# A change to a kernel

A Trainium2 kernel in Tile for eight cores. Each change is traced through the code before it is run; then its result is given, and at the end why.

## The inputs

From the reference program:

~~~python
D_MODEL = 1024
BATCH = 1
SEQ = 256
DEPTH = 2
GRID_W = 64
CTX_LEN = 256
CHUNK = 128
A_GROUP_DIM = 128
A_GROUPS = D_MODEL // A_GROUP_DIM
D_A = A_GROUPS * A_GROUP_DIM
R_HEADS = 4
R_QK_DIM = D_MODEL // 8
R_V_DIM = D_MODEL // 4
D_RQK = R_HEADS * R_QK_DIM
D_RV = R_HEADS * R_V_DIM
D_IN = 2 * D_A + 2 * D_RQK + 2 * D_RV + 2 * D_MODEL
KV_START = 2 * D_A + D_RQK
KV_END = KV_START + D_RQK + D_RV
ROPE_BASE = 10000.0
MOE_GROUPS = 4
EXPERTS_PER_GROUP = 8
N_EXPERTS = MOE_GROUPS * EXPERTS_PER_GROUP
TOP_K = 2
EXPERT_FF = D_MODEL // 2
MOE_BLOCK = 128
EPS = 1e-6
kernel_name = 'hybrid_sgu_retention_hmoe_dit'
_drawn_inputs = setup_float32
def setup_float32(seed: int = 0) -> dict:
    key = jax.random.key(0)
    ks = jax.random.split(key, 24)
    f32 = jnp.float32
    d = D_MODEL
    def nrm(k, shape, s):
        return jax.random.normal(k, shape, f32) * s
    base_logit = jnp.log(2.0 ** (5.0 + jnp.arange(R_HEADS, dtype=f32)) - 1.0)
    return {
        'x': nrm(ks[0], (BATCH, SEQ, d), 1.0),
        'c': nrm(ks[1], (BATCH, d), 1.0),
        'ctx': nrm(ks[2], (BATCH, CTX_LEN, d), 1.0),
        'c_ctx': nrm(ks[3], (d,), 1.0),
        'w_ada': nrm(ks[4], (DEPTH, d, 6 * d), 0.5 * d ** -0.5),
        'b_ada': nrm(ks[5], (DEPTH, 6 * d), 0.02),
        'g_mix': 1.0 + nrm(ks[6], (DEPTH, d), 0.02),
        'g_ffn': 1.0 + nrm(ks[7], (DEPTH, d), 0.02),
        'w_in': nrm(ks[8], (DEPTH, d, D_IN), d ** -0.5),
        'w_s': nrm(ks[9], (DEPTH, A_GROUPS, CHUNK, CHUNK), CHUNK ** -0.5),
        'b_s': 1.0 + nrm(ks[10], (DEPTH, A_GROUPS, CHUNK), 0.02),
        'g_sgu': 1.0 + nrm(ks[11], (DEPTH, D_A), 0.02),
        'decay_logit': base_logit + nrm(ks[12], (DEPTH, 2, R_HEADS), 0.1),
        'w_pa': nrm(ks[13], (DEPTH, D_A, d), D_A ** -0.5),
        'w_pb': nrm(ks[14], (DEPTH, D_RV, d), D_RV ** -0.5),
        'w_out': nrm(ks[15], (DEPTH, d, d), d ** -0.5),
        'w_group': nrm(ks[16], (DEPTH, d, MOE_GROUPS), d ** -0.5),
        'b_group': nrm(ks[17], (DEPTH, MOE_GROUPS), 0.01),
        'w_erouter': nrm(ks[18], (DEPTH, d, N_EXPERTS), d ** -0.5),
        'b_erouter': nrm(ks[19], (DEPTH, N_EXPERTS), 0.01),
        'w1': nrm(ks[20], (DEPTH, N_EXPERTS, d, EXPERT_FF), d ** -0.5),
        'w3': nrm(ks[21], (DEPTH, N_EXPERTS, d, EXPERT_FF), d ** -0.5),
        'w2': nrm(ks[22], (DEPTH, N_EXPERTS, EXPERT_FF, d), EXPERT_FF ** -0.5),
        'g_final': 1.0 + nrm(ks[23], (d,), 0.02),
    }
def setup_float32(seed=0):
    import zlib
    import numpy as np
    out = dict(_drawn_inputs(seed))
    spreads = {}
    factors = {'g_mix': 4.774,
     'g_ffn': 3.173,
     'b_s': 5.356,
     'g_sgu': 8.0,
     'b_group': 8.0,
     'b_erouter': 6.847,
     'g_final': 2.905}
    for name, (base, spread) in spreads.items():
        noise = np.random.default_rng([zlib.crc32(name.encode()), seed]).standard_normal(out[name].shape)
        drawn = base * np.exp(spread * noise) if base else spread * noise
        out[name] = jnp.asarray(drawn.astype(out[name].dtype))
    for name, factor in factors.items():
        out[name] = (out[name] * factor).astype(out[name].dtype)
    return out
def setup_inputs():
    return {k: jnp.asarray(v).astype(jnp.bfloat16) for k, v in setup_float32(0).items()}
~~~

## The kernel

This version passes the check below. Parts that the changes do not touch are left out, as marked.

~~~python
import numpy as np
from concourse import mybir
import concourse.bass as bass
from concourse.kernels.custom_comms import mesh
F32 = mybir.dt.float32
F16 = mybir.dt.float16
BF = mybir.dt.bfloat16
I32 = mybir.dt.int32
AF = mybir.ActivationFunctionType
OP = mybir.AluOpType
AX = mybir.AxisListType
E = mybir.EngineType
# ... lines 13 to 15 left out
CAP = 64
EPS = 1e-6
# ... lines 18 to 26 left out
def _tables():
# ... lines 28 to 30 left out
    rot = np.stack([np.repeat(np.cos(ang), 2, 1).T, np.repeat(np.sin(ang), 2, 1).T], 1).astype(np.float32)
# ... lines 32 to 47 left out
    return dict(rot=rot.astype(np.float16), ex=ex.astype(np.float16), c16=c16, eye=eye)
# ... lines 49 to 51 left out
def _kernel(tc, ins, outs):
    nc = tc.nc
    V, S, P, T = nc.vector, nc.scalar, nc.gpsimd, nc.tensor
    pid = nc.partition_id()
    hv = pid // 2
    jv = pid % 2
    tabs = {k: nc.inline_tensor(v, name="tab_" + k) for k, v in _tables().items()}
    wq = []
    def after(i, first):
        tc.add_manual_dep(i.ins, first.ins.name, mybir.DependencyInfo(mybir.DependencyClass.Sync, mybir.DependencyReason.DATA), reason="order")
# ... lines 62 to 77 left out
    def gather8(dst, src, pat="R p f -> S p R f", aux=False):
        mesh.tile_mesh_allgather_device(tc, dst, src, pat, replica_groups=G8, stream=stream(aux))
    cp = tc.sbuf_pool(name="consts", bufs=1)
# ... lines 81 to 83 left out
    xp = tc.sbuf_pool(name="xch", bufs=3)
    pp = tc.psum_pool(name="ps", bufs=8)
    with cp as cp, wp as wp, ep as ep, ap_ as ac, xp as xp, pp as pp:
        def psum(dt=F32):
            return pp.tile([128, 512 if dt == F32 else 1024], dt, name="ps" if dt == F32 else "psh", tag="ps")
# ... lines 89 to 91 left out
        def rsqrt_act(a):
            S.activation(a, a, AF.Sqrt, scale=1.0 / 1024, bias=epst[:, 0:1])
            V.reciprocal(a, a)
        def warm(src, k):
            pw = psum()
            w = src.shape[-1]
            for i in range(k):
                T.matmul(pw[:, :w], lhsT=src[:, 0:128], rhs=src, start=True, stop=True)
        rows = lambda ap: ap.rearrange("(a p) -> a p", p=128)
        vecA = cp.tile([16, 128], BF, name="vecA")
        S.dma_start(out=vecA[0:8, :], in_=rows(ins["c"][0]))
        S.dma_start(out=vecA[8:16, :], in_=rows(ins["c_ctx"][:]))
        dlb = cp.tile([128, 4], BF, name="dlb")
        S.dma_start(out=dlb[:], in_=ins["decay_logit"][:].rearrange("l d o -> (l d o)").partition_broadcast(128))
        wad0 = ac.tile([128, 8, 256], BF, name="wad0", tag="t4b")
        adv = ins["w_ada"].rearrange("l (k p) c -> l p k c", p=128)
        xin = xp.tile([128, 2, 2, 1024], BF, name="xin", tag="x8")
        for j in range(2):
            nc.sync.dma_start(out=xin[:, 0, j, :], in_=ins["x"][0, j * 128:j * 128 + 128, :])
        for i in range(2):
            nc.sync.dma_start(out=wad0[:, 4 * i:4 * i + 4, :], in_=adv[0][:, 4 * i:4 * i + 4, bass.ds(pid * 256, 256)])
        for j in range(2):
            nc.sync.dma_start(out=xin[:, 1, j, :], in_=ins["ctx"][0, j * 128:j * 128 + 128, :])
        NB = 14
# ... lines 116 to 124 stand in the diff
        ident, swp, tri, ones16 = (c16[:, i, :] for i in range(4))
        vecC = cp.tile([7, 128], BF, name="vecC")
        def load_win(l, names, behind=None):
            win = ins["w_in"][l].rearrange("(k p) c -> p k c", p=128)
            w = {}
            for nm in names:
                if nm in ("w_pa", "w_pb", "w_out"):
                    width, src = 128, ins[nm][l].rearrange("(k p) c -> p k c", p=128)
                else:
                    off, width, idx = {"u": (0, 256, hv), "va": (1024, 256, hv), "q": (2048, 128, hv), "k": (2560, 128, hv), "v": (3072, 256, hv),
                                       "gr": (4096, 256, hv), "ga": (5120, 128, pid), "gb": (6144, 128, pid)}[nm]
                    src = win[:, :, bass.ds(idx * width + off, width)]
                t = wp.tile([128, 8, width], BF, name="w_" + nm, tag="w_" + nm)
                for q in range(2):
                    wdma(t[:, 4 * q:4 * q + 4, :], src[:, 4 * q:4 * q + 4, :], behind=behind)
                w[nm] = t
            return w
        def load_expert(l, e, with_w2=True):
            w1 = ep.tile([128, 8, 512], BF, name="w1", tag="w1", bufs=4)
            w3 = ep.tile([128, 8, 512], BF, name="w3", tag="w3", bufs=4)
            for t, nm in ((w1, "w1"), (w3, "w3")):
                src = ins[nm][l, e].rearrange("(k p) c -> p k c", p=128)
# ... lines 147 to 159 left out
        rot = cp.tile([128, 2, 256], F16, name="rot")
        rotq = cp.tile([128, 2, 128], F16, name="rotq")
# ... lines 162 to 165 left out
        wts = load_win(0, NAMES1[:2])
# ... lines 167 to 180 left out
        ones32 = cp.tile([128, 128], F32, name="ones32")
# ... lines 182 to 184 left out
        mhalf = cp.tile([128, 4], F32, name="mhalf")
# ... lines 186 to 190 left out
        identb = cp.tile([128, 128], BF, name="identb")
# ... lines 192 to 201 left out
        def square(ty):
            S.activation(junk[0][:], xin[:, ty, 0], AF.Square, accum_out=xs[:, ty, 0:1])
            V.tensor_tensor_reduce(out=junk[1][:], in0=xin[:, ty, 1], in1=xin[:, ty, 1], scale=1.0, scalar=0.0, op0=OP.mult, op1=OP.add, accum_out=xs[:, ty, 1:2])
# ... lines 205 to 210 left out
        def transp(ty):
            for kh in range(2):
                px = psum(F16)
                for k in range(4):
                    for j in range(2):
                        T.transpose(px[:, (2 * k + j) * 128:(2 * k + j + 1) * 128], xn[:, ty, j, (4 * kh + k) * 128:(4 * kh + k + 1) * 128], ident)
                pxs.append(px)
        marks = []
        def modulate(ty):
            for k in (0, 4, 1, 5, 2, 6, 3, 7):
                src = pxs[2 * ty + k // 4][:, k % 4 * 256:k % 4 * 256 + 256]
                if k >= 4:
                    S.activation(hT[:, ty, k, :], src, AF.Identity, scale=A1f[:, k, ty:ty + 1], bias=shf[:, k, ty:ty + 1])
                else:
                    i = V.tensor_scalar(out=hT[:, ty, k, :], in0=src, scalar1=A1f[:, k, ty:ty + 1], scalar2=shf[:, k, ty:ty + 1], op0=OP.mult, op1=OP.add)
                    marks.append(i)
# ... lines 227 to 233 stand in the diff
        S.activation(th[:], vA[:], AF.Tanh, scale=0.5)
        V.tensor_scalar(out=th[:], in0=th[:], scalar1=0.5, scalar2=0.5, op0=OP.mult, op1=OP.add)
        V.tensor_tensor(out=cs[:].rearrange("p a b -> p (a b)"), in0=th[:], in1=vA[:], op=OP.mult)
        pm = psum()
        for i in range(2):
            for k in range(8):
                T.matmul(pm[:, 2 * i:2 * i + 2], lhsT=wad0[:, k, i * 128:(i + 1) * 128], rhs=cs[:, :, k], start=(k == 0), stop=(k == 7))
        dec = cp.tile([128, 2, 4, 128], F16, name="dec")
        dl = cp.tile([128, 4], F32, name="dl")
        t4 = cp.tile([128, 4], F32, name="t4")
        V.scalar_tensor_tensor(out=t4[:], in0=dlb[:], scalar=-1.0, in1=dlb[:], op0=OP.mult, op1=OP.min)
        V.tensor_scalar(out=dl[:], in0=dlb[:], scalar1=0.0, scalar2=None, op0=OP.min)
        S.activation(t4[:], t4[:], AF.Exp)
        square(0)
        rstd(0)
        mine0 = cp.tile([128, 4], F32, name="mine0a")
        V.tensor_copy(mine0[:], pm[:, 0:4])
        mf = cp.tile([128, 8, 4], F32, name="mods0a")
        gather8(mf[:], mine0[:])
        square(1)
# ... lines 254 to 266 stand in the diff
        bc8 = lambda o: vd[:, o:o + 8].unsqueeze(2).to_broadcast([128, 8, 2])
        V.tensor_tensor(out=A1f[:], in0=mfv[:, 1], in1=bc8(8), op=OP.add)
        V.scalar_tensor_tensor(out=A1f[:], in0=A1f[:], scalar=1.0, in1=bc8(16), op0=OP.add, op1=OP.mult)
        V.tensor_tensor(out=shf[:], in0=mfv[:, 0], in1=bc8(0), op=OP.add)
        norm(1)
        V.tensor_sub(dl[:], dl[:], t4[:])
        transp(1)
# ... lines 274 to 276 left out
        pxx = psum(BF)
        xobs = []
        def own_block():
            xob = ac.tile([128, 2, 2, 128], BF, name="xob", tag="mT")
            V.tensor_copy(xob[:].rearrange("p t j k -> p (t j) k"), xin[:].rearrange("p t j d -> p (t j) d")[:, :, bass.ds(pid * 128, 128)])
            return xob
        def own_x(xob):
            for t in range(4):
                T.transpose(pxx[:, t * 128:(t + 1) * 128], xob[:, t // 2, t % 2, :], identb[:])
            V.tensor_copy(xT[:].rearrange("p t j k -> p (t j k)"), pxx[:, :512])
        dtmp = {}
        def decay_a(l):
            ta = ac.tile([128, 4, 2, 128], F32, name="ta", tag="t4b")
# ... lines 290 to 310 left out
        def adaln(l, tiles):
# ... lines 312 to 318 left out
            mods = cp.tile([128, 8, 12], F32, name=f"mods{l}")
# ... lines 320 to 322 left out
        def own_mods(l, full, s0):
            o = own[l]
            V.tensor_tensor(out=o[:, s0:6], in0=full[:, :, bass.ds(pid, 1), :].rearrange("p s o c -> p (s o) c"),
                            in1=vc[:, 6 * l + s0:6 * l + 6].unsqueeze(2).to_broadcast([128, 6 - s0, 2]), op=OP.add)
            if s0 == 0:
                V.tensor_scalar(out=A1[:], in0=o[:, 1], scalar1=1.0, scalar2=vc[:, 12 + l:13 + l], op0=OP.add, op1=OP.mult)
        def prep_a(l):
# ... lines 330 to 340 left out
            for ty in range(nt):
# ... lines 342 to 345 left out
                T.matmul(pcb[:, 128 + ty * 128:256 + ty * 128], lhsT=ones32[:], rhs=dg[:], start=True, stop=True)
# ... lines 347 to 349 left out
            gather8(cba[:, :nt * 36], cbs[:, :nt * 36], "R p f -> S (R p) f", aux=True)
            V.tensor_copy(B2b[:, :nt], pcb[:, 128:128 + nt * 128].rearrange("p (t e) -> p t e", t=nt))
            lay[l].update(A2=A2, gt1h=gt1h, wrA=wrA, B2b=B2b, cba=cba)
        def prep_b(l):
# ... lines 354 to 356 left out
            T.matmul(pcs[:, :nt * 36], lhsT=ones32[0:8, :], rhs=lay[l]["cba"][:, :nt * 36], start=True, stop=True)
            for lo, n, src in ((0, 4, slice(0, 4)), (4, 8, bass.ds(hv * 8 + 4, 8))):
                V.tensor_tensor(out=cB[:, :nt, lo:lo + n], in0=pcs[:, :nt * 36].rearrange("p (t e) -> p t e", t=nt)[:, :, src], in1=brb[:, l, src].unsqueeze(1).to_broadcast([128, nt, n]), op=OP.add)
            lay[l]["cB"] = cB
        def layer(l, hT, wts, experts, hook):
            nt = 2 if l == 0 else 1
            n = nt * 128
            M = 2 * n
            NT = 2 * nt
            h_tile = lambda k, j, ty: hT[:, ty, k, j * 128:j * 128 + 128]
            h_all = lambda k: hT[:, :nt, k, :].rearrange("p t (j m) -> p j t m", j=2)
            def x8(nm):
# ... lines 369 to 456 stand in the diff
                for i, (a, t) in enumerate(src):
                    T.matmul(po[:, ty * 256:ty * 256 + 256], lhsT=sc[:, a, :], rhs=v16[:, t, :], start=(i == 0), stop=(i == len(src) - 1))
# ... lines 459 to 481 stand in the diff
                for b in range(2):
# ... lines 483 to 494 stand in the diff
                                       scalar=vc[:, 16 + 2 * l + b:17 + 2 * l + b], in1=bsb[:, 2 * l + b, :].unsqueeze(1).to_broadcast([128, nt, 128]), op0=OP.mult, op1=OP.add)
            ya = ac.tile([128, 512], F16, name="ya", tag="ya")
# ... lines 497 to 503 stand in the diff
                    T.transpose(pot[:, b * n + ty * 128:b * n + ty * 128 + 128], on[:, ty, b * 128:(b + 1) * 128], ident)
            yb = ac.tile([128, 512], F16, name="yb", tag="yb")
            V.scalar_tensor_tensor(out=yb[:, :M], in0=gr[:, :M], scalar=0.5, in1=pot[:, :M], op0=OP.mult, op1=OP.mult)
            ybA = x8("ybA")
            gather8(ybA, yb[:, :M])
# ... lines 509 to 517 stand in the diff
                p_ = psum()
                for k in range(8):
                    T.matmul(p_[:, :M].rearrange("p (j m) -> p j m", j=2), lhsT=wts[nm][:, k, :], rhs=yA[:, k - k % 2:k - k % 2 + 2, (k % 2) * n:(k % 2) * n + n], start=(k == 0), stop=(k == 7))
                V.scalar_tensor_tensor(out=tm[:, ab, :M], in0=sg[:, ab, :M], scalar=1.0, in1=p_[:, :M], op0=OP.add, op1=OP.mult)
            mT = ac.tile([128, 512], F16, name="mT", tag="mT")
            V.tensor_tensor(out=mT[:, :M], in0=tm[:, 0, :M], in1=tm[:, 1, :M], op=OP.add)
            mA = x8("mA")
            gather8(mA, mT[:, :M])
            hook("merged")
            warm(mT[:, :M], 4 * (2 // nt))
# ... lines 528 to 530 left out
            for k in range(8):
                T.matmul(pout[:, :M], lhsT=wts["w_out"][:, k, :], rhs=mA[:, k, :], start=(k == 0), stop=(k == 7))
            for ty in range(nt):
                V.scalar_tensor_tensor(out=xT[:, ty], in0=pout[:, :M].rearrange("p (j t k) -> p j t k", j=2, t=nt)[:, :, ty, :], scalar=d["gt1h"][:, ty:ty + 1], in1=xT[:, ty], op0=OP.mult, op1=OP.add)
            sq = ac.tile([128, 2, 2, 128], BF, name="sq", tag="t2a")
            S.activation(sq[:, :nt], xT[:, :nt], AF.Square)
# ... lines 537 to 552 left out
            tiny = ac.tile([128, 1], F32, name="tiny", tag="tiny")
# ... lines 554 to 613 left out
            pgs = small("pgs", NT)
# ... lines 615 to 634 left out
            for hh in range(4):
                pg_ = psum()
# ... lines 637 to 647 left out
            def up(e, xe=None):
# ... lines 649 to 656 left out
                ta = ac.tile([128, 256], F32, name="ea", tag="ea", bufs=2)
                S.activation(ta[:], p1[:, 0:256], AF.Tanh, scale=0.5)
                V.scalar_tensor_tensor(out=ta[:], in0=ta[:], scalar=1.0, in1=p1[:, 0:256], op0=OP.add, op1=OP.mult)
                at = ac.tile([128, 4, CAP], F16, name="at", tag="at", bufs=2)
# ... lines 661 to 671 left out
            for pr in range(2):
                pc = psum(F16)
# ... lines 674 to 685 left out
            for db in range(8):
                pc = psum()
# ... lines 688 to 690 left out
            def further(e, pmo):
# ... lines 692 to 695 left out
                pg_ = psum()
# ... lines 697 to 702 left out
                pc = psum(F16)
                for t in range(NT):
                    T.transpose(pc[0:CAP, t * 128:(t + 1) * 128], oo[:, t], ident)
                S.copy(cw[0:CAP, 0, :M], pc[0:CAP, :M])
                for hf in range(2):
# ... lines 708 to 710 left out
                    (S.copy if hf == 0 else V.tensor_copy)(y16[0:CAP, 0, hf * 512:(hf + 1) * 512], py[0:CAP, :])
                for db in range(8):
                    pc = psum()
                    T.matmul(pc[:, :M], lhsT=y16[0:CAP, 0, db * 128:(db + 1) * 128], rhs=cw[0:CAP, 0, :M], start=True, stop=True)
                    V.tensor_tensor(out=as_[:, db, :], in0=as_[:, db, :], in1=pc[:, :M], op=OP.add)
# ... lines 716 to 718 left out
                    with tc.If(cnt[e] > CAP):
                        V.tensor_copy(pmo[:], pm_[:, :, e])
                        further(e, pmo)
                        with tc.If(cnt[e] > 2 * CAP):
                            with tc.For_i(0, (cnt[e] - (CAP + 1)) // CAP):
                                further(e, pmo)
# ... lines 725 to 734 stand in the diff
            sq = ac.tile([128, 2, 2, 128], BF, name="sq", tag="t2a")
            S.activation(sq[:, :nt], xT[:, :nt], AF.Square)
            tiny = ac.tile([128, 1], F32, name="tiny", tag="tiny")
            S.activation(tiny[:], ones32[:, 0:1], AF.Sqrt)
            pr = psum()
            for t in range(2 * nt):
                T.matmul(pr[:, t:t + 1], lhsT=sq[:, t % nt, t // nt, :], rhs=onesb[:], start=True, stop=True)
            col = ac.tile([128, 4], F32, name="sscol", tag="sscol")
            V.tensor_copy(col[:, :2 * nt], pr[:, :2 * nt])
            call = ac.tile([128, 8, 4], F32, name="ssall", tag="ssall")
            gather8(call[:, :, :2 * nt], col[:, :2 * nt])
            mid()
            rs = ac.tile([128, 4], F32, name="ssr", tag="ssr")
            V.tensor_reduce(out=rs[:, :2 * nt], in_=call[:, :, :2 * nt].rearrange("p r f -> p f r"), axis=AX.X, op=OP.add)
# ... lines 749 to 755 stand in the diff
                wts.update(load_win(0, NAMES1[4:]))
                for q in range(4):
                    wdma(adr0[:, 2 * q:2 * q + 2, :], adv[0][:, 2 * q:2 * q + 2, bass.ds(pid * 512 + 2048, 512)])
                wts.update(load_win(0, NAMES2))
                pre0.extend([load_expert(0, 0), load_expert(0, 1)])
            elif at == "rotary":
                V.tensor_copy(rotq[:], rot[:, :, bass.ds(jv * 128, 128)])
                decay_b(0)
                xobs.append(own_block())
            elif at == "consts":
                late_constants()
            elif at == "proj":
                own_x(xobs[0])
                mods[0] = adaln(0, [adr0[:, k] for k in range(8)])
                decay_a(1)
                decay_b(1)
            elif at == "merged":
                own_mods(0, mods[0], 2)
                prep_a(0)
            elif at == "stats":
                prep_b(0)
                pre0.extend([load_expert(0, 2), load_expert(0, 3)])
            elif at == "expert" and x == 0:
                for nm, ks, width in (("ga", (0,), 1024), ("gb", (1,), 1024), ("w_pa", (2,), 1024), ("w_pb", (3,), 1024), ("w_out", (4,), 1024), ("gr", (5, 6), 2048), ("u", (7,), 2048)):
                    t = wp.tile([128, width], BF, name="adr1", tag="w_" + nm)
                    for i, k in enumerate(ks):
                        wdma(t[:, i * 768:(i + 1) * 768], adv[1][:, k, bass.ds(pid * 768, 768)])
                        adr1.append(t[:, i * 768:(i + 1) * 768])
                wts1.update(load_win(1, NAMES1[:4]))
            elif at == "combined":
                mods[1] = adaln(1, adr1)
                pace[0] = 3
                wts1.update(load_win(1, NAMES1[4:] + NAMES2))
                pace[0] = 3
# ... lines 790 to 851 stand in the diff
            V.tensor_scalar(out=of[:], in0=xT[:, 0], scalar1=vc[:, 20:21], scalar2=None, op0=OP.mult)
            for j in range(2):
                T.transpose(pf[:, j * 128:(j + 1) * 128], of[:, j], eye32[:])
        rsf = ss_cols(1, out_tokens)
        ob = ac.tile([128, 2, 128], BF, name="ob", tag="hs")
        for j in range(2):
            V.tensor_scalar(out=ob[:, j], in0=pf[:, j * 128:(j + 1) * 128], scalar1=rsf[:, j:j + 1], scalar2=None, op0=OP.mult)
        oall = xp.tile([128, 2, 1024], BF, name="oall", tag="x8")
        gather8(oall[:], ob[:], "R p j c -> S p j (R c)")
        for j in range(2):
            (nc.sync if j == 0 else S).dma_start(out=outs[0][0, j * 128:(j + 1) * 128, :], in_=oall[:, j, :])
~~~

## The check

Each version is built for the chip and then run in the instruction-level simulator with its race detector on. The run must end, and the outputs must be finite and agree with the reference within bounds. A version can fail by a data race, a semaphore race, a deadlock, NaN or inf, wrong values, a read of memory that it has not written, or a refusal by the build. The simulator fills memory that was never written with NaN and refuses most reads of bytes that still belong to an earlier tile. Tile gives a tile its slot at its first write; tiles of one tag take their slots in the order in which the code first writes them, while other ready work may be reordered; a deadlock over slots is found when the kernel is built.

## Change 1, to the kernel above

~~~diff
--- before.py
+++ after.py
@@ -116,9 +116,10 @@
         vecB = cp.tile([NB, 128], BF, name="vecB")
         c16 = cp.tile([128, 4, 128], F16, name="c16")
         P.dma_start(out=c16[:], in_=tabs["c16"][:])
-        vecD = cp.tile([24, 128], BF, name="vecD")
+        vecD = cp.tile([32, 128], BF, name="vecD")
         P.dma_start(out=vecD[0:16, :], in_=rows(ins["b_ada"][0, 0:2048]))
         P.dma_start(out=vecD[16:24, :], in_=rows(ins["g_mix"][0]))
+        P.dma_start(out=vecD[24:32, :], in_=rows(ins["b_ada"][1, 0:1024]))
         for l in range(2):
             P.dma_start(out=vecB[6 * l:6 * l + 6, :], in_=ins["b_ada"][l].rearrange("(s d p) -> s d p", d=8, p=128)[:, bass.ds(pid, 1), :].rearrange("s o p -> (s o) p"))
         P.dma_start(out=vecB[12:14, :], in_=ins["g_mix"][:, bass.ds(pid * 128, 128)])
@@ -227,7 +228,7 @@
         own = [cp.tile([128, 6, 2], F32, name=f"own{l}") for l in range(2)]
         A1 = cp.tile([128, 2], F32, name="A1")
         vc = cp.tile([128, 24], F32, name="vc")
-        vd = cp.tile([128, 24], F32, name="vd")
+        vd = cp.tile([128, 32], F32, name="vd")
         xn = xp.tile([128, 2, 2, 1024], F16, name="xn", tag="x8")
         hT = xp.tile([128, 2, 8, 256], F16, name="hT", tag="x8")
         pxs = []
@@ -254,13 +255,13 @@
         S.activation(t4[:], t4[:], AF.Ln, bias=1.0)
         S.activation(tiny0[:], ones32[:, 0:1], AF.Tanh)
         pvb = psum(BF)
-        T.transpose(pvb[:, 0:24], vecD[:], identb[:24, :24])
-        T.transpose(pvb[:, 24:24 + NB], vecB[:], identb[:NB, :NB])
+        T.transpose(pvb[:, 0:32], vecD[:], identb[:32, :32])
+        T.transpose(pvb[:, 32:32 + NB], vecB[:], identb[:NB, :NB])
         norm(0)
         rstd(1)
         transp(0)
-        V.tensor_copy(vd[:], pvb[:, 0:24])
-        V.tensor_copy(vc[:, 0:NB], pvb[:, 24:24 + NB])
+        V.tensor_copy(vd[:], pvb[:, 0:32])
+        V.tensor_copy(vc[:, 0:NB], pvb[:, 32:32 + NB])
         mfv = mf[:].rearrange("p r f -> p (r f)").rearrange("p (s d c) -> p s d c", s=2, c=2)
         shf = cp.tile([128, 8, 2], F32, name="shf")
         A1f = cp.tile([128, 8, 2], F32, name="A1f")
@@ -369,88 +370,177 @@
                 t = xp.tile([128, 8, 512], F16, name=nm, tag="x8")
                 return t[:].rearrange("p r f -> p (r f)")[:, :8 * M].rearrange("p (r f) -> p r f", r=8)
             kT = ac.tile([128, 2, 2, 128], F16, name="kT", tag="kT")
-            def keys(ty):
-                pk = psum()
-                for k in range(8):
-                    T.matmul(pk[:, :256], lhsT=wts["k"][:, k, :], rhs=hT[:, ty, k, :], start=(k == 0), stop=(k == 7))
-                (V.tensor_copy if ty == 0 else S.copy)(kT[:, :, ty, :], pk[:, :256].rearrange("p (j m) -> p j m", j=2))
-            ho = ac.tile([128, 2, 8, 128], F16, name="ho", tag="t4a")
-            def own_tokens(ty):
-                V.tensor_copy(ho[:, ty], hT[:, ty].rearrange("p k (j m) -> p k j m", j=2)[:, :, bass.ds(jv, 1), :].rearrange("p k o m -> p k (o m)"))
-            hook("start")
-            keys(0)
-            own_tokens(0)
-            if l == 0:
-                keys(1)
-                own_tokens(1)
             qT = ac.tile([128, 256], F16, name="qT", tag="qT")
-            pq = psum()
-            for k in range(8):
-                T.matmul(pq[:, :n], lhsT=wts["q"][:, k, :], rhs=ho[:, :nt, k, :], start=(k == 0), stop=(k == 7))
-            V.tensor_copy(qT[:, :n], pq[:, :n])
             rt = ac.tile([128, 384], F32, name="rt", tag="t2a")
             rt2 = ac.tile([128, 384], F32, name="rt2", tag="t2b")
-            hook("rotary")
-            V.tensor_tensor(out=rt2[:, 0:256].rearrange("p (a b) -> p a b", a=2), in0=kT[:, :, 0, :], in1=rot[:, 0, :].rearrange("p (a b) -> p a b", a=2), op=OP.mult)
-            V.tensor_tensor(out=rt2[:, 256:384], in0=qT[:, 0:128], in1=rotq[:, 0, :], op=OP.mult)
             vg = ac.tile([128, 2, 256], F32, name="vg", tag="t2c")
             st = ac.tile([128, 2, 2], F32, name="st", tag="st")
-            pva = psum()
-            for ty in range(nt):
-                for k in range(8):
-                    T.matmul(pva[:, ty * 256:ty * 256 + 256], lhsT=ho[:, ty, k, :], rhs=wts["va"][:, k, :], start=(k == 0), stop=(k == 7))
-            for ty in range(nt):
-                S.activation(vg[:, ty], pva[:, ty * 256:ty * 256 + 256], AF.Gelu_apprx_tanh, accum_out=st[:, ty, 0:1])
             sqv = ac.tile([128, 256], F32, name="sqv", tag="sqv")
-            for ty in range(nt):
-                S.activation(sqv[:], vg[:, ty], AF.Square, accum_out=st[:, ty, 1:2])
             sta = ac.tile([128, 8, 4], F32, name="sta", tag="sta")
-            gather8(sta[:, :, :2 * nt], st[:, :nt].rearrange("p a b -> p (a b)"))
-            psw = psum()
-            T.matmul(psw[:, 0:256], lhsT=swp, rhs=kT[:, :, 0, :], start=True, stop=True)
-            T.matmul(psw[:, 256:384], lhsT=swp, rhs=qT[:, 0:128], start=True, stop=True)
-            V.tensor_tensor(out=rt[:, 0:256], in0=psw[:, 0:256], in1=rot[:, 1, :], op=OP.mult)
-            V.tensor_tensor(out=rt[:, 256:384], in0=psw[:, 256:384], in1=rotq[:, 1, :], op=OP.mult)
-            V.tensor_tensor(out=kT[:, :, 0, :], in0=rt[:, 0:256].rearrange("p (a b) -> p a b", a=2), in1=rt2[:, 0:256].rearrange("p (a b) -> p a b", a=2), op=OP.add)
-            V.tensor_tensor(out=qT[:, 0:128], in0=rt[:, 256:384], in1=rt2[:, 256:384], op=OP.add)
+            uT = ac.tile([128, 512], F16, name="uT", tag="uT")
+            v16 = ac.tile([128, 4, 256], F16, name="v16", tag="t2d")
+            sc = ac.tile([128, 6, 128], F16, name="sc", tag="sc")
+            mu = ac.tile([128, 2, 2], F32, name="mu", tag="mu")
+            m2 = ac.tile([128, 2], F32, name="m2", tag="m2")
+            vn = ac.tile([128, 2, 256], F16, name="vn", tag="vn")
+            ho = ac.tile([128, 2, 8, 128], F16, name="ho", tag="t4a") if l == 0 else None
+            def gelu_stats(pva):
+                for ty in range(nt):
+                    S.activation(vg[:, ty], pva[:, ty * 256:ty * 256 + 256], AF.Gelu_apprx_tanh, accum_out=st[:, ty, 0:1])
+                for ty in range(nt):
+                    S.activation(sqv[:], vg[:, ty], AF.Square, accum_out=st[:, ty, 1:2])
+                gather8(sta[:, :, :2 * nt], st[:, :nt].rearrange("p a b -> p (a b)"))
+            def rotary_a():
+                V.tensor_tensor(out=rt2[:, 0:256].rearrange("p (a b) -> p a b", a=2), in0=kT[:, :, 0, :], in1=rot[:, 0, :].rearrange("p (a b) -> p a b", a=2), op=OP.mult)
+                V.tensor_tensor(out=rt2[:, 256:384], in0=qT[:, 0:128], in1=rotq[:, 0, :], op=OP.mult)
+            def rotary_b():
+                psw = psum()
+                T.matmul(psw[:, 0:256], lhsT=swp, rhs=kT[:, :, 0, :], start=True, stop=True)
+                T.matmul(psw[:, 256:384], lhsT=swp, rhs=qT[:, 0:128], start=True, stop=True)
+                V.tensor_tensor(out=rt[:, 0:256], in0=psw[:, 0:256], in1=rot[:, 1, :], op=OP.mult)
+                V.tensor_tensor(out=rt[:, 256:384], in0=psw[:, 256:384], in1=rotq[:, 1, :], op=OP.mult)
+                V.tensor_tensor(out=kT[:, :, 0, :], in0=rt[:, 0:256].rearrange("p (a b) -> p a b", a=2), in1=rt2[:, 0:256].rearrange("p (a b) -> p a b", a=2), op=OP.add)
+                V.tensor_tensor(out=qT[:, 0:128], in0=rt[:, 256:384], in1=rt2[:, 256:384], op=OP.add)
+            def scores():
+                psc = psum()
+                for t in range(4):
+                    T.matmul(psc[:, t * 128:(t + 1) * 128], lhsT=kT[:, t // 2, t % 2, :], rhs=qT[:, 0:128], start=True, stop=True)
+                V.tensor_tensor(out=sc[:, 0:4, :].rearrange("p a b -> p (a b)"), in0=psc[:, :512], in1=dec[:, l].rearrange("p a b -> p (a b)"), op=OP.mult)
+            def va_stats():
+                V.tensor_reduce(out=mu[:, :nt], in_=sta[:, :, :2 * nt].rearrange("p (h j) (t s) -> p j t s h", j=2, s=2)[:, bass.ds(jv, 1)].rearrange("p o t s h -> p (o t) s h"), axis=AX.X, op=OP.add)
+                V.tensor_scalar(out=mu[:, :nt], in0=mu[:, :nt], scalar1=1.0 / 1024, scalar2=None, op0=OP.mult)
+                V.tensor_tensor(out=m2[:, :nt], in0=mu[:, :nt, 0], in1=mu[:, :nt, 0], op=OP.mult)
+                V.tensor_tensor(out=mu[:, :nt, 1], in0=mu[:, :nt, 1], in1=m2[:, :nt], op=OP.subtract)
+                V.tensor_scalar(out=mu[:, :nt, 1], in0=mu[:, :nt, 1], scalar1=0.0, scalar2=EPS, op0=OP.max, op1=OP.add)
+                P.tensor_tensor(out=mu[:, :nt, 1], in0=mu[:, :nt, 1], in1=mhalf[:, :nt], op=OP.pow)
+            def gate_a():
+                for ty in range(nt):
+                    V.tensor_scalar(out=vn[:, ty], in0=vg[:, ty], scalar1=mu[:, ty, 0:1], scalar2=mu[:, ty, 1:2], op0=OP.subtract, op1=OP.mult)
             def projT(nm):
                 p_ = psum()
                 for b in range(2):
                     for k in range(8):
                         T.matmul(p_[:, b * n:(b + 1) * n], lhsT=wts[nm][:, k, b * 128:(b + 1) * 128], rhs=ho[:, :nt, k, :], start=(k == 0), stop=(k == 7))
                 return p_[:, :M]
-            uT = ac.tile([128, 512], F16, name="uT", tag="uT")
-            if l == 1:
-                keys(1)
-                S.activation(uT[:, :M], projT("u"), AF.Gelu_apprx_tanh)
-            v16 = ac.tile([128, 4, 256], F16, name="v16", tag="t2d")
-            sc = ac.tile([128, 6, 128], F16, name="sc", tag="sc")
-            def values(j):
-                pvv = psum()
+            def front0():
+                def keys(ty):
+                    pk = psum()
+                    for k in range(8):
+                        T.matmul(pk[:, :256], lhsT=wts["k"][:, k, :], rhs=hT[:, ty, k, :], start=(k == 0), stop=(k == 7))
+                    (V.tensor_copy if ty == 0 else S.copy)(kT[:, :, ty, :], pk[:, :256].rearrange("p (j m) -> p j m", j=2))
+                def own_tokens(ty):
+                    V.tensor_copy(ho[:, ty], hT[:, ty].rearrange("p k (j m) -> p k j m", j=2)[:, :, bass.ds(jv, 1), :].rearrange("p k o m -> p k (o m)"))
+                def values(j):
+                    pvv = psum()
+                    for ty in range(2):
+                        for k in range(8):
+                            T.matmul(pvv[:, ty * 256:ty * 256 + 256], lhsT=h_tile(k, j, ty), rhs=wts["v"][:, k, :], start=(k == 0), stop=(k == 7))
+                    S.copy(v16[:, 2 * j:2 * j + 2, :].rearrange("p a b -> p (a b)"), pvv[:, :512])
                 for ty in range(2):
+                    keys(ty)
+                    own_tokens(ty)
+                pq = psum()
+                for k in range(8):
+                    T.matmul(pq[:, :n], lhsT=wts["q"][:, k, :], rhs=ho[:, :nt, k, :], start=(k == 0), stop=(k == 7))
+                V.tensor_copy(qT[:, :n], pq[:, :n])
+                hook("rotary")
+                rotary_a()
+                pva = psum()
+                for ty in range(nt):
                     for k in range(8):
-                        T.matmul(pvv[:, ty * 256:ty * 256 + 256], lhsT=h_tile(k, j, ty), rhs=wts["v"][:, k, :], start=(k == 0), stop=(k == 7))
-                S.copy(v16[:, 2 * j:2 * j + 2, :].rearrange("p a b -> p (a b)"), pvv[:, :512])
-            values(0)
-            psc = psum()
-            for t in range(4):
-                T.matmul(psc[:, t * 128:(t + 1) * 128], lhsT=kT[:, t // 2, t % 2, :], rhs=qT[:, 0:128], start=True, stop=True)
-            V.tensor_tensor(out=sc[:, 0:4, :].rearrange("p a b -> p (a b)"), in0=psc[:, :512], in1=dec[:, l].rearrange("p a b -> p (a b)"), op=OP.mult)
-            if nt == 2:
+                        T.matmul(pva[:, ty * 256:ty * 256 + 256], lhsT=ho[:, ty, k, :], rhs=wts["va"][:, k, :], start=(k == 0), stop=(k == 7))
+                gelu_stats(pva)
+                rotary_b()
+                values(0)
+                scores()
                 psc2 = psum()
                 for j in range(2):
                     T.matmul(psc2[:, j * 128:(j + 1) * 128], lhsT=kT[:, j, 1, :], rhs=qT[:, 128:256], start=True, stop=True)
                 V.tensor_tensor(out=sc[:, 4:6, :], in0=psc2[:, :256].rearrange("p (a b) -> p a b", a=2), in1=dec[:, l].rearrange("p (j t) i -> p j t i", t=2)[:, :, 0, :], op=OP.mult)
-            values(1)
-            hook("consts")
-            mu = ac.tile([128, 2, 2], F32, name="mu", tag="mu")
-            V.tensor_reduce(out=mu[:, :nt], in_=sta[:, :, :2 * nt].rearrange("p (h j) (t s) -> p j t s h", j=2, s=2)[:, bass.ds(jv, 1)].rearrange("p o t s h -> p (o t) s h"), axis=AX.X, op=OP.add)
-            V.tensor_scalar(out=mu[:, :nt], in0=mu[:, :nt], scalar1=1.0 / 1024, scalar2=None, op0=OP.mult)
-            m2 = ac.tile([128, 2], F32, name="m2", tag="m2")
-            V.tensor_tensor(out=m2[:, :nt], in0=mu[:, :nt, 0], in1=mu[:, :nt, 0], op=OP.mult)
-            V.tensor_tensor(out=mu[:, :nt, 1], in0=mu[:, :nt, 1], in1=m2[:, :nt], op=OP.subtract)
-            V.tensor_scalar(out=mu[:, :nt, 1], in0=mu[:, :nt, 1], scalar1=0.0, scalar2=EPS, op0=OP.max, op1=OP.add)
-            P.tensor_tensor(out=mu[:, :nt, 1], in0=mu[:, :nt, 1], in1=mhalf[:, :nt], op=OP.pow)
+                values(1)
+                hook("consts")
+                va_stats()
+            def front1():
+                ho1 = ac.tile([128, 8, 130], F16, name="ho1", tag="t4a")
+                V.tensor_copy(ho1[:, :, 128:129], d1["sh"][:, :, 0:1])
+                V.tensor_copy(ho1[:, :, 0:128], hT[:, 0, :, 0:256].rearrange("p k (j m) -> p k j m", j=2)[:, :, bass.ds(jv, 1), :].rearrange("p k o m -> p k (o m)"))
+                def keys(ty):
+                    pk = psum()
+                    for k in range(8):
+                        T.matmul(pk[:, :257], lhsT=wts["k"][:, k, :], rhs=hT[:, ty, k, 0:257], start=(k == 0), stop=(k == 7))
+                    return pk
+                def keys_out(ty, pk):
+                    tk = ac.tile([128, 256], F32, name="tk", tag="ea", bufs=2)
+                    V.tensor_tensor(out=tk[:], in0=pk[:, 0:256], in1=rb[:, ty], op=OP.mult)
+                    V.tensor_copy(kb[:, ty:ty + 1], pk[:, 256:257])
+                    o = kT[:, :, ty, :]
+                    i = tk[:].rearrange("p (j m) -> p j m", j=2)
+                    if ty == 0:
+                        V.tensor_scalar(out=o, in0=i, scalar1=kb[:, 0:1], scalar2=None, op0=OP.add)
+                    else:
+                        S.activation(o, i, AF.Identity, bias=kb[:, 1:2])
+                def values(ty):
+                    pvv = psum()
+                    for j in range(2):
+                        for k in range(8):
+                            T.matmul(pvv[:, j * 256:j * 256 + 256], lhsT=hT[:, ty, k, j * 128:j * 128 + 128], rhs=wts["v"][:, k, :], start=(k == 0), stop=(k == 7))
+                    return pvv
+                def values_out(ty, pvv):
+                    for j in range(2):
+                        V.scalar_tensor_tensor(out=v16[:, 2 * j + ty, :], in0=pvv[:, j * 256:j * 256 + 256], scalar=rs1[:, 2 * ty + j:2 * ty + j + 1], in1=bt[:, 1 + ty], op0=OP.mult, op1=OP.add)
+                kb = ac.tile([128, 8], F32, name="kb", tag="kb")
+                rso = ac.tile([128, 1], F32, name="rso", tag="rso")
+                pk = keys(0)
+                pva = psum()
+                for k in range(8):
+                    T.matmul(pva[:, 0:256], lhsT=ho1[:, k, 0:128], rhs=wts["va"][:, k, :], start=(k == 0), stop=(k == 7))
+                pq = psum()
+                for k in range(8):
+                    T.matmul(pq[:, :129], lhsT=wts["q"][:, k, :], rhs=ho1[:, k, 0:129], start=(k == 0), stop=(k == 7))
+                hook("scales")
+                V.tensor_copy(rso[:], rs1[:, bass.ds(jv, 1)])
+                vaN = ac.tile([128, 256], F32, name="vaN", tag="ea", bufs=2)
+                V.scalar_tensor_tensor(out=vaN[:], in0=pva[:, 0:256], scalar=rso[:], in1=bt[:, 0], op0=OP.mult, op1=OP.add)
+                gelu_stats(vaN)
+                hook("rb")
+                keys_out(0, pk)
+                tq = ac.tile([128, 256], F32, name="tq", tag="ea", bufs=2)
+                V.tensor_tensor(out=tq[:, 0:128], in0=pq[:, 0:128], in1=rbo[:], op=OP.mult)
+                V.tensor_copy(kb[:, 2:3], pq[:, 128:129])
+                V.tensor_scalar(out=qT[:, 0:128], in0=tq[:, 0:128], scalar1=kb[:, 2:3], scalar2=None, op0=OP.add)
+                rotary_a()
+                pu = proj1("u", ho1)
+                px = values(0)
+                values_out(0, px)
+                rotary_b()
+                pc = keys(1)
+                tu, ub = scaled(pu, 1.0)
+                for b in range(2):
+                    S.activation(uT[:, b * 128:(b + 1) * 128], tu[:, b], AF.Gelu_apprx_tanh, bias=ub[:, b:b + 1])
+                keys_out(1, pc)
+                px = values(1)
+                va_stats()
+                gate_a()
+                scores()
+                values_out(1, px)
+                return ho1
+            def proj1(nm, ho1):
+                p_ = psum()
+                for b in range(2):
+                    for k in range(8):
+                        T.matmul(p_[:, b * 129:b * 129 + 129], lhsT=wts[nm][:, k, b * 128:(b + 1) * 128], rhs=ho1[:, k, 0:129], start=(k == 0), stop=(k == 7))
+                return p_[:, 0:258].rearrange("p (b m) -> p b m", b=2)
+            def scaled(p_, f):
+                t_ = ac.tile([128, 2, 128], F32, name="tsc", tag="ea", bufs=2)
+                b_ = ac.tile([128, 2], F32, name="bsc", tag="bsc", bufs=2)
+                V.tensor_tensor(out=t_[:], in0=p_[:, :, 0:128], in1=rbo[:].unsqueeze(1).to_broadcast([128, 2, 128]), op=OP.mult)
+                V.tensor_scalar(out=b_[:].unsqueeze(2), in0=p_[:, :, 128:129], scalar1=f, scalar2=None, op0=OP.mult)
+                return t_, b_
+            hook("start")
+            if l == 0:
+                front0()
+            else:
+                ho1 = front1()
             po = psum()
             for ty in range(nt):
                 src = [(t, t) for t in range(4)] if ty == 0 else [(4, 1), (5, 3)]
@@ -459,23 +549,14 @@
             mv = ac.tile([128, 2, 2], F32, name="mv", tag="mv")
             on = ac.tile([128, 2, 256], F16, name="on", tag="on")
             bn = ac.tile([128, 2, 6], F32, name="bn", tag="bn")
-            vn = ac.tile([128, 2, 256], F16, name="vn", tag="vn")
-            nb = ac.tile([128, 2], F32, name="nb", tag="nb")
-            def gate_a():
-                for ty in range(nt):
-                    V.tensor_scalar(out=vn[:, ty], in0=vg[:, ty], scalar1=mu[:, ty, 0:1], scalar2=mu[:, ty, 1:2], op0=OP.subtract, op1=OP.mult)
             def norm_b():
                 for ty in range(nt):
                     V.bn_stats(out=bn[:, ty], in_=po[:, ty * 256:ty * 256 + 256])
                 for ty in range(nt):
                     V.bn_aggr(out=mv[:, ty], in_=bn[:, ty])
                 rsqrt_pool(mv[:, :nt, 1])
-            if l == 1:
-                gate_a()
-                norm_b()
-            else:
+            if l == 0:
                 S.activation(uT[:, :M], projT("u"), AF.Gelu_apprx_tanh)
-                norm_b()
                 gate_a()
             psg = psum()
             def gating():
@@ -483,12 +564,16 @@
                     for ty in range(nt):
                         T.matmul(psg[:, b * n + ty * 128:b * n + ty * 128 + 128], lhsT=vn[:, ty, b * 128:(b + 1) * 128], rhs=wsT[:, 2 * l + b, :], start=True, stop=True)
             gating()
-            pg = projT("gr")
             gr = ac.tile([128, 512], F32, name="gr", tag="t2b")
-            S.activation(gr[:, :M], pg, AF.Tanh, scale=0.5)
-            V.scalar_tensor_tensor(out=nb[:, :nt], in0=mv[:, :nt, 0], scalar=-1.0, in1=mv[:, :nt, 1], op0=OP.mult, op1=OP.mult)
-            for ty in range(nt):
-                S.activation(on[:, ty], po[:, ty * 256:ty * 256 + 256], AF.Identity, scale=mv[:, ty, 1:2], bias=nb[:, ty:ty + 1])
+            if l == 0:
+                pg = projT("gr")
+            else:
+                ts, bs = scaled(proj1("gr", ho1), 1.0)
+                pg = ac.tile([128, 256], F32, name="pgs", tag="sqv")
+                for b in range(2):
+                    V.tensor_scalar(out=pg[:, b * 128:(b + 1) * 128], in0=ts[:, b], scalar1=bs[:, b:b + 1], scalar2=None, op0=OP.add)
+            S.activation(gr[:, :M], pg[:, :M], AF.Tanh, scale=0.5)
+            norm_b()
             sy = ac.tile([128, 512], F32, name="sy", tag="t2a")
             for b in range(2):
                 V.scalar_tensor_tensor(out=sy[:, b * n:(b + 1) * n].rearrange("p (t k) -> p t k", t=nt), in0=psg[:, b * n:(b + 1) * n].rearrange("p (t k) -> p t k", t=nt),
@@ -497,7 +582,9 @@
             V.tensor_tensor(out=ya[:, :M], in0=sy[:, :M], in1=uT[:, :M], op=OP.mult)
             yaA = x8("yaA")
             gather8(yaA, ya[:, :M])
-            V.scalar_tensor_tensor(out=gr[:, :M], in0=gr[:, :M], scalar=1.0, in1=pg, op0=OP.add, op1=OP.mult)
+            for ty in range(nt):
+                V.tensor_scalar(out=on[:, ty], in0=po[:, ty * 256:ty * 256 + 256], scalar1=mv[:, ty, 0:1], scalar2=mv[:, ty, 1:2], op0=OP.subtract, op1=OP.mult)
+            V.scalar_tensor_tensor(out=gr[:, :M], in0=gr[:, :M], scalar=1.0, in1=pg[:, :M], op0=OP.add, op1=OP.mult)
             pot = psum(F16)
             for b in range(2):
                 for ty in range(nt):
@@ -509,9 +596,18 @@
             sg = ac.tile([128, 2, 512], F16, name="sg", tag="t2e")
             for ab, nm in ((0, "ga"), (1, "gb")):
                 pg_ = psum()
-                for k in range(8):
-                    T.matmul(pg_[:, :M], lhsT=wts[nm][:, k, :], rhs=h_all(k), start=(k == 0), stop=(k == 7))
-                S.activation(sg[:, ab, :M], pg_[:, :M], AF.Tanh, scale=0.5)
+                if l == 0:
+                    for k in range(8):
+                        T.matmul(pg_[:, :M], lhsT=wts[nm][:, k, :], rhs=h_all(k), start=(k == 0), stop=(k == 7))
+                    S.activation(sg[:, ab, :M], pg_[:, :M], AF.Tanh, scale=0.5)
+                else:
+                    for k in range(8):
+                        T.matmul(pg_[:, :257], lhsT=wts[nm][:, k, :], rhs=hT[:, 0, k, 0:257], start=(k == 0), stop=(k == 7))
+                    tg = ac.tile([128, 256], F32, name="tg", tag="ea", bufs=2)
+                    bg = ac.tile([128, 2], F32, name="bg", tag="bsc", bufs=2)
+                    V.tensor_tensor(out=tg[:], in0=pg_[:, 0:256], in1=rb[:, 0], op=OP.mult)
+                    V.tensor_scalar(out=bg[:, 0:1], in0=pg_[:, 256:257], scalar1=0.5, scalar2=None, op0=OP.mult)
+                    S.activation(sg[:, ab, :M], tg[:], AF.Tanh, scale=0.5, bias=bg[:, 0:1])
             hook("proj")
             tm = ac.tile([128, 2, 512], F32, name="tm", tag="t4b")
             for ab, nm, yA in ((0, "w_pa", yaA), (1, "w_pb", ybA)):
@@ -725,10 +821,12 @@
             hook("combined")
             ar = x8("arec")
             mesh.tile_mesh_alltoall_device(tc, ar, as_, "R p S f -> S p R f", replica_groups=G8, stream=stream(False))
+            hook("sent")
             warm(as_[:, 7, :], 8 * (2 // nt))
             pz = psum()
             for r in range(8):
                 T.matmul(pz[:, :M], lhsT=ident, rhs=ar[:, r, :], start=(r == 0), stop=(r == 7))
+            hook("summed")
             for ty in range(nt):
                 V.scalar_tensor_tensor(out=xT[:, ty], in0=pz[:, :M].rearrange("p (j t k) -> p j t k", j=2, t=nt)[:, :, ty, :], scalar=own[l][:, 5, ty:ty + 1], in1=xT[:, ty], op0=OP.mult, op1=OP.add)
         def ss_cols(nt, mid):
@@ -749,7 +847,7 @@
             rsqrt_act(rs[:, :2 * nt])
             return rs
         adr0 = ep.tile([128, 8, 512], BF, name="adr0", tag="w2", bufs=4)
-        pre0, pre1, wts1, mods, adr1 = [], [], {}, {}, []
+        pre0, pre1, wts1, mods, adr1, d1 = [], [], {}, {}, [], {}
         def hook0(at, x=None):
             if at == "start":
                 load_tables()
@@ -790,62 +888,69 @@
                 for e in range(3):
                     pre1.append(load_expert(1, e))
                 pre1.append(load_expert(1, 3))
+            elif at == "sent":
+                own_mods(1, mods[1], 0)
+                V.tensor_tensor(out=d1["sh"][:], in0=mods[1][:, 0], in1=bc8(24), op=OP.add)
+                V.tensor_copy(hR[:, :, :, 256:257], d1["sh"][:].rearrange("p k t -> p t k").unsqueeze(3))
+                d1["shB"] = ac.tile([128, 8, 2, 128], F16, name="shB", tag="t4b")
+                V.tensor_copy(d1["shB"][:], d1["sh"][:].unsqueeze(3).to_broadcast([128, 8, 2, 128]))
+            elif at == "summed":
+                shift_products(0)
         def hook1(at, x=None):
-            if at == "rotary":
-                scales(1)
-                normalize(1)
+            if at == "scales":
+                scales()
+            elif at == "rb":
+                V.tensor_copy(rb[:], prb[:, :512].rearrange("p (t m) -> p t m", t=2))
+                V.tensor_copy(rbo[:], rb[:, 0, bass.ds(jv * 128, 128)])
             elif at == "proj":
                 prep_a(1)
             elif at == "stats":
                 prep_b(1)
+        d1["sh"] = cp.tile([128, 8, 2], F16, name="sh1")
+        hR = xp.tile([128, 2, 8, 258], F16, name="hR", tag="x8")
+        bt = ac.tile([128, 3, 256], F16, name="bt", tag="t2e")
+        pbs = []
+        def shift_products(i):
+            pb = psum()
+            for a, (nm, ty) in enumerate(((("va", 0), ("v", 0)), (("v", 1),))[i]):
+                for k in range(8):
+                    T.matmul(pb[:, a * 256:a * 256 + 256], lhsT=d1["shB"][:, k, ty, :], rhs=wts1[nm][:, k, :], start=(k == 0), stop=(k == 7))
+            pbs.append(pb)
         layer(0, hT, wts, pre0, hook0)
-        own_mods(1, mods[1], 0)
         hA = ac.tile([128, 2, 256], F16, name="hA", tag="hs")
-        hR = xp.tile([128, 2, 8, 256], F16, name="hR", tag="x8")
         sq = ac.tile([128, 2, 2, 128], BF, name="sq", tag="t2a")
         xf = xT[:].rearrange("p t j k -> p t (j k)")
         S.activation(hA[:, 0], xf[:, 0], AF.Identity, scale=A1[:, 0:1])
-        gather8(hR[:, 0], hA[:, 0])
+        gather8(hR[:, 0, :, 0:256], hA[:, 0])
         S.activation(sq[:, 0], xT[:, 0], AF.Square)
         V.tensor_tensor(out=sq[:, 1], in0=xT[:, 1], in1=xT[:, 1], op=OP.mult)
         pr = psum()
         for t in range(4):
             T.matmul(pr[:, t:t + 1], lhsT=sq[:, t // 2, t % 2, :], rhs=onesb[:], start=True, stop=True)
-        col = ac.tile([128, 6], F32, name="col", tag="col")
-        V.tensor_copy(col[:, 4:6], own[1][:, 0])
-        V.tensor_copy(col[:, 0:4], pr[:, 0:4])
-        call = cp.tile([128, 8, 6], F32, name="call")
+        col = ac.tile([128, 4], F32, name="col", tag="col")
+        V.tensor_copy(col[:], pr[:, 0:4])
+        call = cp.tile([128, 8, 4], F32, name="call")
         gather8(call[:], col[:])
         S.activation(hA[:, 1], xf[:, 1], AF.Identity, scale=A1[:, 1:2])
-        gather8(hR[:, 1], hA[:, 1])
+        gather8(hR[:, 1, :, 0:256], hA[:, 1])
         tiny = ac.tile([128, 1], F32, name="tiny", tag="tiny")
         S.activation(tiny[:], ones32[:, 0:1], AF.Sqrt)
-        warm(sq[:].rearrange("p t j k -> p (t j k)"), 10)
+        shift_products(1)
+        S.copy(bt[:, 0:2].rearrange("p a b -> p (a b)"), pbs[0][:, :512])
+        S.copy(bt[:, 2], pbs[1][:, :256])
         rs1 = ac.tile([128, 4], F32, name="rs1", tag="rs")
-        V.tensor_reduce(out=rs1[:], in_=call[:, :, 0:4].rearrange("p r f -> p f r"), axis=AX.X, op=OP.add)
-        rsqrt_act(rs1[:])
         dgr = ac.tile([128, 4, 128], F16, name="dgr", tag="uT")
         rb = ac.tile([128, 2, 256], F16, name="rb", tag="yb")
+        rbo = ac.tile([128, 128], F16, name="rbo", tag="rbo")
         prb = psum()
-        def scales(ty):
-            for j in range(2):
-                t = 2 * ty + j
+        def scales():
+            V.tensor_reduce(out=rs1[:], in_=call[:].rearrange("p r f -> p f r"), axis=AX.X, op=OP.add)
+            rsqrt_act(rs1[:])
+            S.activation(tiny[:], ones32[:, 0:1], AF.Gelu_apprx_tanh)
+            for t in range(4):
                 V.tensor_scalar(out=dgr[:, t], in0=ident, scalar1=rs1[:, t:t + 1], scalar2=None, op0=OP.mult)
-            T.matmul(prb[:, ty * 256:ty * 256 + 256], lhsT=ones16, rhs=dgr[:, 2 * ty:2 * ty + 2].rearrange("p a b -> p (a b)"), start=True, stop=True)
-        hT1 = xp.tile([128, 2, 8, 256], F16, name="hT1", tag="x8")
-        def normalize(ty):
-            V.tensor_copy(rb[:, ty], prb[:, ty * 256:ty * 256 + 256])
-            for kh in range(2):
-                hk = hR[:, ty, kh * 4:kh * 4 + 4, :]
-                V.tensor_tensor(out=hk, in0=hk, in1=rb[:, ty].unsqueeze(1).to_broadcast([128, 4, 256]), op=OP.mult)
-                for k in range(kh * 4, kh * 4 + 4):
-                    if k in (0, 1, 4):
-                        S.activation(hT1[:, ty, k, :], hR[:, ty, k, :], AF.Identity, bias=call[:, k, 4 + ty:5 + ty])
-                    else:
-                        V.tensor_scalar(out=hT1[:, ty, k, :], in0=hR[:, ty, k, :], scalar1=call[:, k, 4 + ty:5 + ty], scalar2=None, op0=OP.add)
-        scales(0)
-        normalize(0)
-        layer(1, hT1, wts1, pre1, hook1)
+            T.matmul(prb[:, :512], lhsT=ones16, rhs=dgr[:].rearrange("p a b -> p (a b)"), start=True, stop=True)
+        layer(1, hR, wts1, pre1, hook1)
         of = ac.tile([128, 2, 128], F32, name="of", tag="t2b")
         pf = psum()
         def out_tokens():
~~~

### Trace

1. Hunks in order.
 - `vecD` goes to 32 rows (adds `b_ada[1, 0:1024]`) and `vd` to 32 columns; the transposes into `pvb` shift to 0:32 and 32:46.
 - `layer` splits into `front0` and `front1`. Layer 1 now projects unnormalised `hR` and adds scale and shift afterwards. New tiles: `ho1` (t4a), `kb`, `rso`, `tk`/`vaN`/`tq`/`tsc`/`tg` (ea, 2 slots), `bsc`, `pgs` (sqv).
 - `norm_b` moves, `nb` goes, `on` is made on Vector.
 - Gates `ga`/`gb` get a layer 1 branch that reads `rb[:, 0]`.
 - Hooks `sent` and `summed` are added; `hR` becomes 258 wide with its first write in `sent`; `shB` (t4b), `bt` (t2e), `rbo` appear; `hT1` and `normalize` go; `call` shrinks to 4 columns.

2. Bias vectors. Rows 0:16, 16:24 and 24:32 of `vecD` are all written by DMAs, so the 32-row transpose reads no unwritten row. `pvb` columns 32:46 go to `vc[:, 0:NB]`, NB = 14. Is `bc8(24)` the layer 1 shift? `vd[:, 24+d]` holds block d of the first 1024 entries, chunk s = 0. `own_mods` takes `full[:, :, bass.ds(pid, 1), :]` as p s o c, so `mods[1][:, 0]` is [128, 8, 2] of s = 0. The old `col[:, 4:6]` carried `own[1][:, 0]`, the same shift. The operands agree.

3. Names in `sent`. `mods[1]` is set in `combined`, just before the all-to-all; `d1["sh"]` and `hR` are assigned before `layer(0, ...)`. `own_mods(1, mods[1], 0)` fills `A1` before `hA` reads it. `hR[:, :, :, 256:257]` is [128, 2, 8, 1], and "p k t -> p t k" with unsqueeze(3) gives that shape. In `summed`, `wts1` has all NAMES1 entries, from `expert` and `combined`.

4. Tag x8, three slots. First-write order at the end of layer 0 is `arec`, then `hR`. Could `hR` wait for something that waits for it? The `pz` matmuls read `ar` and the `warm` reads `as_`; neither needs `hR`. If `as_` is also x8 (its line is left out), `as_`, `ar` and `hR` make three. In layer 1: `hR`, `yaA`, `ybA`, then `mA` needs a release. `hR` is last read by the `gb` matmul, which needs neither `mA` nor the gathers. One x8 tile fewer than with `hT1`. The slot grows from 8192 to 2*8*258*2 = 8256 bytes, 192 in all; the other new tags add a few hundred bytes. The total cannot be formed.

5. Gather destinations. `gather8(hR[:, 0, :, 0:256], hA[:, 0])` writes 256 columns of each 258-column row, the same [128, 8, 256] shape with a stride. Column 256 comes from Vector, in disjoint bytes. Matmuls read 0:257; column 257 is unwritten, and no printed line reads it. For `ho1`, 0:128 and 128 are written, 129 is not; reads stop at 0:129. No NaN enters.

6. Shift products. `shB[:, k, ty, :]` as lhsT is sh[k] repeated 128 times, so every output row is sh·W. `pbs[0]` holds va (ty 0) at 0:256 and v (ty 0) at 256:512; `pbs[1]` holds v (ty 1). The second group's start clears the bank's written-bits, as the Trainium skill's PSUM page states, but only after the first group has finished, and the data stays. Each group's later matmuls add on their own columns. `bt[:, 0]` serves `vaN`, and `bt[:, 1 + ty]` serves `values_out`.

7. Layer 1 algebra. Keys: `pk` columns 0:256 times `rb[:, ty]`, plus column 256. Since `hR[:, ty, k, 256]` is sh, this is W(h·r + sh). Values: v16 index 2j+ty, scale `rs1[:, 2*ty + j]`. `rs1` column t comes from `sq[:, t // 2, t % 2, :]`, so t = 2ty+j. First trip ty=0, j=0: index 0, scale 0; last ty=1, j=1: index 3, scale 3. Scores pair `kT[:, t // 2, t % 2]` with index t: consistent. `rso` = column jv is ty 0, half jv, matching `ho1`. Gate: 0.5·tg + 0.5·b equals 0.5·(tg+b). `gr` adds `bs` with f = 1.0. All agree.

8. Operand rules. `pk`, `pva`, `pq`, `pvv`, `p_` are each the one PSUM input beside SBUF `rb`, `bt` or `rbo`; the PSUM page allows Vector one. Widths 257, 258 and 512 fp32 fit a bank. The pool engine's pow touches `mu` and `mv` in SBUF only. No reduction narrows to 16 bits: `rs1` and `mu` are F32.

9. Tag `uT`: `dgr` is first written in `scales()`, read by the `prb` matmul, and `uT` is written only after `rotary_b`. Early tile() calls take no slot. Tag `t2e`: `bt` is last read by `values_out(1, px)`, before `sg`. Tag `t4b`: `shB` is last read by `shift_products(1)`, before `tm`. Tag `sqv`: `pgs` follows the Square writes. Tag `t4a`: `ho1` is last read by `proj1("gr", ho1)`.

10. Tag `yb` is the hard one. `rb` is written in hook `rb` and now read by `tg = pg_ * rb[:, 0]` in the gate loop, while `yb` of the same tag is first written earlier in the code, before `gather8(ybA, ...)`. If the tag has one slot (the pool line is left out), `yb` must wait for both `tg` instructions. Is that a cycle? `tg` needs `pg_`, hence `hR` and `wts["ga"]`, an ea slot and a PSUM bank. The ea order is vaN, tk, tq, tsc, tk, tsc, tg, tg: `tg` 0 takes the slot of the second `tk`, freed by its Identity activation; `tg` 1 that of the second `tsc`, freed by the `pgs` lines. bsc: ub and bs are freed by the Gelu and the `pgs` lines. `sg` takes `bt`'s slot, already free. PSUM: `pot` is held until `yb` is written, `psg` and `po` may be too; with `pg_` twice that is five of eight. Nothing on the way needs `yb` or `ybA`. Ready work may be reordered, so both `tg` go first, `rb` is released and `yb` follows. The order costs time but closes no cycle.

11. PSUM and ea in `front1`. `prb`, `pk`, `pva`, `pq` are open together; `pva` goes with `vaN`, `prb` with `rb`, `pk` and `pq` after their copies into `kb`. Then `pu`, `px`, `psw`, `pc` come: at most eight even if all overlapped. `vaN` is freed by the Gelu, which writes only `st` and `vg`.

12. Moved parts. `on` = (po − mean)·rstd replaces scale and bias with the same value, and `rsqrt_pool` precedes it in `norm_b`. For layer 0, `ho` is written by `own_tokens` before `pq`, `va`, `u` and `gr`. `pg[:, :M]` suits both branches. `tiny` is rewritten by the Gelu line in `scales()` before the layer's own `tiny`. `h_all` would mis-split 258 columns, but its printed use is now in the l == 0 branch only.

13. Weighing. No fault was followed to a failure. The riskiest new access is `rb[:, 0]` after `yb` in one tag; `in1=rb[:, 0]` needs only `pg_[:, 0:256]`, so it can run ahead. Left-out pool sizes and hidden tag users leave some doubt, mostly toward a build deadlock. The forecast is that the version passes.

Verdict before the run: it passes the check (chance of passing: 77 in 100).

### Result

The version deadlocked.

~~~text
concourse.bass_interp.DeadlockException: Deadlock detected!
Tile yb_3251 (needed by I-3252, InstTensorScalarPtr from kernel.py::593) is waiting for a slot of tag 'yb' (without tag= or offset=, a tile's tag is its name) of pool 'acts' (bufs=1); all of that tag's slots are held by rb_3018.
Tile sa2_3371 (needed by I-3373, InstRemoteDMABroadcastHostgenTriggerAnt from custom_comms/mesh.py::135) is waiting for a slot of tag 'x8' of pool 'xch' (bufs=3); all of that tag's slots are held by mA_3336, yaA_3239, ybA_3253.
If the tiles on a line above must be live at the same time, raise bufs= for their tag or give some of them another tag.
Core 0, ins I-3258, InstRemoteDMABroadcastHostgenTriggerAnt from custom_comms/mesh.py::144 deadlocked waiting for instruction I-3252, InstTensorScalarPtr from kernel.py::593 to complete in instruction I-3258
Core 0, ins I-3259, InstRemoteWaitInc from custom_comms/mesh.py::156 deadlocked waiting for instruction I-3258, InstRemoteDMABroadcastHostgenTriggerAnt from custom_comms/mesh.py::144 to complete in instruction I-3259
Core 0, ins I-3272, InstTensorTensor from kernel.py::608 deadlocked waiting for instruction I-3252, InstTensorScalarPtr from kernel.py::593 to start in instruction I-3272
Core 0, ins I-3273, InstTensorScalarPtr from kernel.py::609 deadlocked waiting for instruction I-3272, InstTensorTensor from kernel.py::608 to start in instruction I-3273
Core 0, ins I-3274, InstActivation from kernel.py::610 deadlocked waiting for instruction I-3272, InstTensorTensor from kernel.py::608 to complete in instruction I-3274
Core 0, ins I-3274, InstActivation from kernel.py::610 deadlocked waiting for instruction I-3273, InstTensorScalarPtr from kernel.py::609 to complete in instruction I-3274
Core 0, ins I-3286, InstTensorTensor from kernel.py::608 deadlocked waiting for instruction I-3272, InstTensorTensor from kernel.py::608 to start in instruction I-3286
[cut]
~~~

## Trying a fix

The message gives tag `yb` one slot, held by `rb_3018`, while I-3252 (line 593) waits to write `yb_3251`. The change set this off by reading `rb[:, 0]` in the layer 1 gate loop, later in the code than `yb`'s first write. Those readers, I-3272 and I-3286 (line 608), wait behind I-3252 on the Vector engine, so `rb` is never released and the cycle closes; step 10 assumed that they would pass it. I-3258 and I-3259 wait for the same write, and the `x8` line is likely a consequence. The repair takes `rb` off `yb`'s slot. Tag `t4b` adds no space: `shB` is last read by `shift_products(1)` before hook `rb`, and `tm` is first written after both gates. No other printed tile shows the slip. The message is cut.

~~~diff
--- before.py
+++ after.py
@@ -941,5 +941,5 @@
         rs1 = ac.tile([128, 4], F32, name="rs1", tag="rs")
         dgr = ac.tile([128, 4, 128], F16, name="dgr", tag="uT")
-        rb = ac.tile([128, 2, 256], F16, name="rb", tag="yb")
+        rb = ac.tile([128, 2, 256], F16, name="rb", tag="t4b")
         rbo = ac.tile([128, 128], F16, name="rbo", tag="rbo")
         prb = psum()
~~~

`yb` gets a free slot, so the gates follow it in Vector order. The slot of `t4b` is now passed from `shB` to `rb` to `tm`, each after the last read of the tile before it; `rb` takes 1024 bytes per partition where `tm` already takes 4096. A left-out `t4b` tile written between hook `rb` and the gates would deadlock again. A race around the strided gathers into `hR`, or wrong values, may have been hidden by the deadlock. Chance of passing: 77 in 100.

The patched version passed the check.

The run confirms that a slot for `rb` apart from `yb` ends the deadlock and that the values hold, though the patched version was not run on a chip. That cures the fault. The new slot order follows the code order of the printed lines: `tm`'s first write reads `sg[:, 0]` and follows both `tg` lines on Vector, and the matmuls that read `shB` precede the `prb` matmul on TensorE. Correction: "I-3258 and I-3259 wait for the same write"; in the message I-3259 waits for I-3258.

## Why change 1 failed

The deciding rule: in a tag with one slot, the next tile's first write waits for the last read of the tile before it. The message supplies both the one slot and a gate line that waits for the `yb` write to start. Neither gate line uses data from `yb`, so that wait is likely Vector's issue order. Before the change, `rb` was read only in `normalize(ty)`, last called in hook "rotary", ahead of `yb`.

On a chip. The build stops while the instructions are being ordered, so no program exists and nothing reaches a chip.

The trace in hindsight. Step 10 found the exact pair and considered the single slot, then closed it wrongly: "Ready work may be reordered, so both `tg` go first". That turned a permission into a guarantee. It checked that no data or slot path led from `tg` back to `yb`, but left out that both are Vector instructions, so that issue order could be such a path. Step 13 repeated the error with "it can run ahead".

Step 11 also miscounts. "at most eight even if all overlapped" omits the second `px` and `psc`; `front1` with `prb` makes ten PSUM tiles, so the total did not close the question. The message names no wait on tag `ps`, and the patched version passes with those lines unchanged.

The trace named no other fault.

To carry over. When a change adds a later read of a tile, check whether that read, or an instruction that it waits for, now follows the first write of the tile that takes its slot, on that write's engine in code order. With one slot, do not count on the scheduler to move the read ahead.
